# A change to a kernel

A Trainium2 kernel in raw Bass. Each change is traced through the code before it is run; then its result is given, and at the end why.

## The inputs

From the reference program:

~~~python
D_MODEL = 1024
BATCH = 1
SEQ = 256
DEPTH = 2
DEC_BATCH = 8
DEC_SEQ = 4
PAST_LEN = 2048
PAGE_SIZE = 128
CHUNK = 128
N_GROUPS_A = 8
D_A = 1024
GROUP_A = D_A // N_GROUPS_A
D_B = 1024
CONV_W = 3
D_PLE = 256
N_KEYS = 128
N_EXPERTS = N_KEYS * N_KEYS
PEER_HEADS = 8
D_QUERY = 256
D_HALF = D_QUERY // 2
TOPK = 16
PEER_BLOCK = 256
EPS = 1e-6
D_IN = 2 * D_A + 3 * D_B + 2 * D_MODEL
kernel_name = 'hybrid_gmlp_shortconv_peer_decoder_step'
_drawn_inputs = setup_inputs
def setup_inputs(seed: int = 0) -> dict:
    key = jax.random.key(seed)
    ks = jax.random.split(key, 32)
    f32 = jnp.float32
    nrm = lambda k, s, sc: (jax.random.normal(k, s, f32) * sc).astype(f32)
    gain = lambda k, s: 1.0 + 0.02 * jax.random.normal(k, s, f32)
    return {
        'x_prompt': nrm(ks[0], (BATCH, SEQ, D_MODEL), 1.0),
        'x_sample': nrm(ks[1], (DEC_BATCH, DEC_SEQ, D_MODEL), 1.0),
        'state_conv': nrm(ks[2], (DEPTH, DEC_BATCH, CONV_W - 1, D_B), 1.0),
        'p_prompt': nrm(ks[3], (DEPTH, BATCH, SEQ, D_PLE), 1.0),
        'p_sample': nrm(ks[4], (DEPTH, DEC_BATCH, DEC_SEQ, D_PLE), 1.0),
        'ln1': gain(ks[5], (DEPTH, D_MODEL)),
        'w_in': nrm(ks[6], (DEPTH, D_MODEL, D_IN), D_MODEL ** -0.5),
        'ln_v': gain(ks[7], (DEPTH, D_A)),
        'w_s': nrm(ks[8], (DEPTH, N_GROUPS_A, CHUNK, CHUNK), CHUNK ** -0.5),
        'b_s': gain(ks[9], (DEPTH, N_GROUPS_A, CHUNK)),
        'conv_w': nrm(ks[10], (DEPTH, CONV_W, D_B), CONV_W ** -0.5),
        'w_a': nrm(ks[11], (DEPTH, D_A, D_MODEL), D_A ** -0.5),
        'w_b': nrm(ks[12], (DEPTH, D_B, D_MODEL), D_B ** -0.5),
        'w_o': nrm(ks[13], (DEPTH, D_MODEL, D_MODEL), D_MODEL ** -0.5),
        'ln2': gain(ks[14], (DEPTH, D_MODEL)),
        'w_q': nrm(ks[15], (DEPTH, D_MODEL, PEER_HEADS * D_QUERY), D_MODEL ** -0.5),
        'k1': nrm(ks[16], (DEPTH, N_KEYS, D_HALF), D_HALF ** -0.5),
        'k2': nrm(ks[17], (DEPTH, N_KEYS, D_HALF), D_HALF ** -0.5),
        'u_tab': nrm(ks[18], (DEPTH, N_EXPERTS, D_MODEL), D_MODEL ** -0.5),
        'v_tab': nrm(ks[19], (DEPTH, N_EXPERTS, D_MODEL), PEER_HEADS ** -0.5),
        'ln3': gain(ks[20], (DEPTH, D_MODEL)),
        'w_pg': nrm(ks[21], (DEPTH, D_MODEL, D_MODEL), D_MODEL ** -0.5),
        'w_ple': nrm(ks[22], (DEPTH, D_PLE, D_MODEL), D_PLE ** -0.5),
        'ln_f': gain(ks[23], (D_MODEL,)),
    }
def setup_inputs(seed=0):
    import zlib
    import numpy as np
    out = dict(_drawn_inputs(seed))
    spreads = {}
    factors = {'ln3': 19.532, 'ln_f': 8.435}
    for name, (base, spread) in spreads.items():
        noise = np.random.default_rng([zlib.crc32(name.encode()), seed]).standard_normal(out[name].shape)
        drawn = base * np.exp(spread * noise) if base else spread * noise
        out[name] = __import__('jax').numpy.asarray(drawn.astype(out[name].dtype))
    for name, factor in factors.items():
        out[name] = (out[name] * factor).astype(out[name].dtype)
    return out
~~~

## The kernel

This version passes the check below. Parts that the changes do not touch are left out, as marked.

~~~python
import concourse.bass as bass
from concourse import mybir
from contextlib import ExitStack
P = 128
DEPTH = 2
D = 1024
C = D // P
SEQ, DEC_B, DEC_S = 256, 8, 4
DEC = DEC_B * DEC_S
T = SEQ + DEC
CHUNK = 128
GROUPS = 8
HEADS = 8
KEYS = 128
TOPK = 16
D_PLE = 256
CP = D_PLE // P
EPS = 1e-6
TILES = SEQ // P
PER_BLOCK = P // DEC
S_BLOCKS = HEADS // PER_BLOCK
BLOCKS = S_BLOCKS + TILES * HEADS
PAIRS = BLOCKS // 2
PICKS = S_BLOCKS * TOPK
RING = 3
N_EXPERTS = KEYS * KEYS
W_SCALE = 32768.0
W_TINY = 2.0 ** -24
EXT = 2 + SEQ + DEC_B * (2 + DEC_S)
SEGS = ["v", "u", "c", "x", "b", "ga", "gb"]
Q_A = 14
Q_B = 16
Q_O = 18
Q_Q = 20
Q_U = 24
Q_V = Q_U + KEYS // 4
Q_PLE = Q_V + KEYS // 4
Q_PG = Q_PLE + 1
QUADS = Q_PG + 2
UNITS = 4 * QUADS
U_MIX = 16
GROUP = 4
N_GROUPS = SEQ // GROUP
PER_QUAD = N_GROUPS // U_MIX
U_ONLY = 3
U_TOP = KEYS // 4 - U_ONLY - U_MIX
N_FINE = 4 * (U_TOP + U_ONLY)
LOWS = KEYS + 1
E_MIX = 4 * (U_TOP + U_ONLY)
EVACS = UNITS - KEYS - 2 * 4
NORMS = 4
SQUARES = 4 * C
V_BANK = [0, 1, 2, 3, 5, 6, 7, 4]
OUT_BANK = [4, 5, 6, 7, 2, 3, 4, 5]
PLE_BANK = [0, 0, 6, 2]
GATE_BANK = [0, 1, 2, 3, 5, 6, 7, 3]
PREPS = 8 * C + CP
T_OPS = 4 * C
HALF = KEYS // 8
X_UNITS = C * T // SEQ
X_UPS = 2 * C
F32 = mybir.dt.float32
F32R = mybir.dt.float32r
F16 = mybir.dt.float16
U32 = mybir.dt.uint32
ALU = mybir.AluOpType
ACT = mybir.ActivationFunctionType
AX = mybir.AxisListType
LOWEST = -3.0e38
def hybrid_trunk(nc, stream, u_rows, x_in, pe_in, conv_in, gains_in, ws_in, ws_blk_in, bias_in, keys_in,
                 y_out, conv_out, v_out):
    ctx = ExitStack()
    with ctx:
        def sb(name, shape, dt, where=ctx):
            return where.enter_context(nc.sbuf_tensor(name, shape, dt))
        def sem(name):
            return ctx.enter_context(nc.semaphore(name))
        raw = sb("raw", [P, 4, D], F32)
        w_hi = sb("w_hi", [P, 2, D], F32R)
        w_lo = sb("w_lo", [P, 2, D], F32R)
        h_hi = sb("h_hi", [P, C, T], F32R)
        h_lo = sb("h_lo", [P, C, T], F32R)
        gains = sb("gains", [P, DEPTH, 8, C], F32)
        iota = sb("iota", [P, P], F32)
        ident = sb("ident", [P, P], F32)
        ones = sb("ones", [P, P], F32)
        eps = sb("eps", [P, 1], F32)
        spare = sb("spare", [P, 1], F32)
        routeT = sb("routeT", [P, 4, SEQ], F32)
        one_hot = ExitStack()
        hot_a = sb("hot_a", [P, 3, GROUP, P], F16, one_hot)
        w_up = sb("w_up", [P, SEQ], F16, one_hot)
        one_hot.close()
        ring_c = sb("ring_c", [P, D], F32)
        pe_op = sb("pe_op", [P, CP, T], F32)
        fold = sb("fold", [P, DEC], F32)
        row_base = sb("row_base", [P, 2], F32)
        front = ExitStack()
        x = sb("x", [P, C, T], F32, front)
        z = sb("z", [P, 7 * C, T], F32, front)
# ... lines 101 to 111 left out
        after = sb("after", [P, C, 2 + 2 * DEC_B], F32, mixer)
# ... lines 113 to 125 left out
        mat = sb("mat", [P, KEYS, SEQ], F32)
        ring2 = sb("ring2", [P, 2, D], F32)
        opening = ExitStack()
        m_first = sb("m_first", [P, 2, SEQ], F32R, opening)
        opening.close()
        one_hot = ExitStack()
        hot_b = sb("hot_b", [P, 3, GROUP, P], F16, one_hot)
        one_hot.close()
        acc = sb("acc", [P, D], F32)
        xs = sb("xs", [P, D], F32)
        rows = sb("rows", [P, 2, PICKS], U32)
        expert = sb("expert", [P, PICKS], F32)
        share = sb("share", [P, PICKS], F32)
        act_s = sb("act_s", [P, PICKS], F32)
        total = sb("total", [P, BLOCKS], F32)
        def spaced(tensor, at, stride, n):
            rows = tensor[:, :, :].rearrange("p c t -> p (c t)")
            return [rows[:, at + k * stride:at + k * stride + SEQ] for k in range(n)]
        prompt_hi = [spaced(h_hi, 0, 288, C), spaced(h_hi, 8, 288, C)]
        prompt_lo = [spaced(h_lo, 0, 288, C), spaced(h_lo, 8, 288, C)]
        mixed_hi = [spaced(h_hi, 0, 256, 4), spaced(h_hi, 8, 256, 4)]
        mixed_lo = [spaced(h_lo, 0, 256, 4), spaced(h_lo, 8, 256, 4)]
        copies = ring2[:, 0, :].rearrange("p (c k) -> p c k", c=C)
        hots = [hot_a, hot_b]
        ring = [ring2[:, 0, :], ring2[:, 1, :], ring_c[:, :]]
        sq = ext[:, :, 0:T]
        v_sum = z[:, 2 * C:3 * C, :].rearrange("p c t -> p (c t)")[:, 0:TILES * D].rearrange("p (i n) -> p i n", i=TILES)
        keys = z[:, 2 * C, 0:2 * KEYS].rearrange("p (h k) -> p h k", h=2)
        cut = hit[:, 0:2, :, :].rearrange("p r (h a) b -> p (r h) (a b)", h=2)
        cand = hit[:, 2:4, :, :]
        cand2 = row[:, :, :].rearrange("p (r h) (a b) -> p r (h a) b", r=2, b=TOPK)
        ps = ctx.enter_context(nc.psum_tensor("ps", [P, 8, 512], F32))
        iota_ps = ps[:, 7, 0:P]
        share_ps = ps[:, 6, 0:SEQ]
        conv = z[:, 0:C + 1, :].rearrange("p c t -> p (c t)")[:, 0:C * EXT].rearrange("p (c n) -> p c n", c=C)
        def small(at, n):
            return ps[:, 6, at:at + n]
        bestf = small(0, 64).rearrange("p (h k) -> p h k", h=4)
        best2 = small(64, 64).rearrange("p (h k) -> p h k", h=4)
        pick2 = small(128, 64).bitcast(U32).rearrange("p (h k) -> p h k", h=4)
        pickf = small(192, 64).rearrange("p (h k) -> p h k", h=4)
        inverse = small(256, BLOCKS)
        x_keep = nc.dram_tensor("x_keep", (P, C * T), F32, kind="Internal").ap()
# ... lines 169 to 246 left out
        def flat(ap):
            return ap.rearrange("p a b -> p (a b)")
        def sample(ap):
            return ap.rearrange("p c (b s) -> p c b s", b=DEC_B)
        def unit_ap(tensor, k):
            return tensor[:, bass.ds(k, 1), :].rearrange("p o n -> p (o n)")
# ... lines 253 to 274 left out
        def _(pool):
            v_rows = stream.rearrange("k p n -> (k p) n")
            pool.iota(iota[:, :], [[1, P]], base=0, channel_multiplier=0,
                      allow_small_or_imprecise_dtypes=True).then_inc(const_pool, 1)
            pool.wait_ge(const_dve, 3)
            pool.affine_select(ident[:, :], ident[:, :], [[-1, P]], ALU.is_equal, 0.0, base=0,
                               channel_multiplier=1).then_inc(const_pool, 1)
            def sum_chunks(n, direct=0):
                acc = sq[:, 0, :]
                for k in range(1, C - direct):
                    pool.wait_ge(sq_ok, n + k + 1)
                    a = pool.tensor_tensor(acc, acc, sq[:, k, :], ALU.add)
                    if k < C - direct - 1:
                        pool.drain()
                a.then_inc(sum_ok, 1)
# ... lines 290 to 348 left out
                def lower(k, lo_col, hi_col):
                    return pool.tensor_tensor(w_lo[:, k % 2, lo_col:hi_col], raw[:, k, lo_col:hi_col],
                                              w_hi[:, k % 2, lo_col:hi_col].bitcast(F32), ALU.subtract)
# ... lines 352 to 357 left out
                def gather(k):
                    table, at = (u_rows, 0) if k < PICKS else (v_rows, 1)
                    if k >= RING:
                        pool.wait_ge(ring_used, L * (2 * PICKS) + (k - RING + 1))
                        pool.sem_inc(passed, 1)
                    pool.indirect_dma_start(ring[k % RING], None, table,
                                            bass.IndirectOffsetOnAxis(ap=rows[:, at, k % PICKS:k % PICKS + 1], axis=0)
                                            ).then_inc(ring_in[k % RING], 16)
# ... lines 366 to 369 left out
                def lower_unit(q, j):
                    pool.wait_ge(hi, L * UNITS + q * 4 + (j + 3))
                    lower((j + 2) % 4, 0, D // 2).then_inc(lo_half, 1)
                    lower((j + 2) % 4, D // 2, D).then_inc(lo, 1)
# ... lines 374 to 394 left out
        def _(act):
# ... lines 396 to 398 left out
            def squares(c):
                act.activation(sq[:, c, :], x[:, c, :], ACT.Square).then_inc(sq_ok, 1)
            act.activation(spare[:, :], eps[:, :], ACT.Copy)
            act.wait_ge(raw_in[0], 16)
            act.activation(w_hi[:, 0, :], raw[:, 0, :], ACT.Copy).then_inc(hi, 1)
            act.wait_ge(gains_got, 16)
            for c in range(C):
                act.wait_ge(x_got[c // 2], 16)
                act.activation(h_hi[:, c, :], x[:, c, :], ACT.Copy, scale=gains[:, 0, 0, c:c + 1]).then_inc(op_hi, 1)
            act.wait_ge(raw_in[1], 16)
            act.activation(w_hi[:, 1, :], raw[:, 1, :], ACT.Copy).then_inc(hi, 1)
            for c in range(C):
                squares(c)
            for L in range(DEPTH):
                q0 = L * QUADS
                u0 = L * UNITS
                def split(q, j):
                    act.wait_ge(raw_in[j], (q0 + q) * 16 + 16)
                    act.activation(w_hi[:, j % 2, :], raw[:, j, :], ACT.Copy).then_inc(hi, 1)
                def split_ple(j):
                    act.wait_ge(raw_in[j], (q0 + Q_PLE) * 16 + 16)
                    act.activation(w_hi[:, j % 2, 0:D // 2], raw[:, j, 0:D // 2], ACT.Copy).then_inc(hi, 1)
                def segment(q_first, quads, evacuate):
                    with act.Fori(0, quads) as i:
                        for j in range(4):
                            act.wait_ge(mm, u0 + i * 4 + (4 * q_first + j + 1))
                            evacuate(i, j).then_inc(evac, 1)
                            split(i + (q_first + (j + 2) // 4), (j + 2) % 4)
                def fine_segment(first, quads, beside=None):
                    with act.Fori(first, first + quads) as i:
                        for j in range(4):
                            k = (j + 2) % 4
                            act.wait_ge(mm_half, L * N_FINE + i * 4 + (j + 1))
                            act.wait_ge(raw_in[k], (q0 + i) * 16 + (16 * (Q_U + (j + 2) // 4) + 16))
                            act.activation(w_hi[:, k % 2, 0:D // 2], raw[:, k, 0:D // 2], ACT.Copy
                                           ).then_inc(hi_half, 1)
                            act.wait_ge(mm, u0 + i * 4 + (4 * Q_U + j + 1))
                            act.activation(w_hi[:, k % 2, D // 2:D], raw[:, k, D // 2:D], ACT.Copy
                                           ).then_inc(hi, 1)
                            act.activation(unit_ap(mat, i * 4 + j), ps[:, j, 0:SEQ], ACT.Gelu_apprx_tanh
                                           ).then_inc(evac, 1)
                            if beside is not None:
                                beside(i * 4 + j, j)
                def bring_table(func):
                    act.activation(spare[:, :], eps[:, :], func)
                def mean_root(n):
                    bring_table(ACT.Sqrt)
                    act.wait_ge(ss_ok, L * NORMS + n)
                    act.activation(root[:, :], ps[:, 4, 0:T], ACT.Sqrt, bias=eps[:, 0:1],
                                   scale=1.0 / D).then_inc(rt_ok, 1)
                def upper(dst, src, scale=1.0):
                    act.activation(dst, src, ACT.Copy, scale=scale).then_inc(op_hi, 1)
                def gain(kind, c):
                    return gains[:, :, :, :].rearrange("p l k c -> p (l k c)")[:, bass.ds(L * (8 * C) + kind * C + c, 1)]
                def emptied(n):
                    act.wait_ge(evac, L * EVACS + (n + 5))
                def to_z(first, func):
                    def evacuate(i, j):
                        return act.activation(unit_ap(z, i * 4 + (first + j)), ps[:, j, 0:T], func)
                    return evacuate
                def step(q, j):
                    act.wait_ge(mm, u0 + q * 4 + (j + 1))
                    split(q + (j + 2) // 4, (j + 2) % 4)
                def gelu(n):
                    emptied(n)
                    return act.activation(unit_ap(z, n), unit_ap(z, n), ACT.Gelu_apprx_tanh)
# ... lines 465 to 490 left out
                def to_rows(k):
                    act.wait_ge(tr_ok, L * 3 + (k + 1))
                    for half in range(2):
                        rows = P if k < 2 else DEC
                        a = act.activation(v_tok[0:rows, k, half * 512:half * 512 + 512],
                                           ps[0:rows, 4 + (2 * k + half) % 4, :], ACT.Copy)
                    a.then_inc(tok_ok, 1)
# ... lines 498 to 502 left out
                def mixed(c):
                    act.wait_ge(s_used, L * GROUPS + (c + 1))
                    upper(h_hi[:, c, :], z[:, 8 + c, :])
                def first_tap(c):
                    if c == C - 1:
                        act.wait_ge(op_lo, L * PREPS + (2 * C + 1))
                        act.sem_inc(passed, 1)
                    act.wait_ge(cx_ok, L * C + (c + 1))
                    act.activation(conv[:, c, 0:EXT - 2], ext[:, c, 0:EXT - 2], ACT.Copy, scale=taps[:, 0, c:c + 1]
                                   ).then_inc(tap_ok[0], 1)
# ... lines 513 to 570 left out
                def one_tiles(e, n):
                    return act.activation(mat[:, bass.ds(e, n), :].rearrange("p o t -> p (o t)"),
                                          ones[:, 0:1].to_broadcast([P, n * SEQ]), ACT.Copy)
# ... lines 574 to 582 left out
                def low_halves(g, b, of):
                    act.wait_ge(hot_up, L * N_GROUPS + g + 1)
                    for t in of:
                        act.activation(hots[b][:, 2, t, :], hots[b][:, 0, t, :], ACT.Copy,
                                       scale=routeT[:, 3, bass.ds(g * GROUP + t, 1)]).then_inc(hot_low, 1)
                def mixing_gelu(j):
                    act.activation(ps[:, j, 0:SEQ], ps[:, j, 0:SEQ], ACT.Gelu_apprx_tanh).then_inc(au_ok, 1)
                def mat_upper(e, j):
                    act.activation(mixed_hi[L][j], unit_ap(mat, e), ACT.Copy).then_inc(m_hi, 1)
                def rest_of_ones(u, j):
                    if j == 2:
                        act.wait_ge(rT_in, L + 1)
                        low_halves(0, 0, range(GROUP))
                    one_tiles((u - (E_MIX - 4)) * below + E_MIX, below)
# ... lines 597 to 618 left out
                act.sem_inc(passed, 1)
                def expert_quads(first, last):
                    with act.Fori(first, last) as i:
                        for j in range(4):
                            k = (j + 2) % 4
                            act.wait_ge(v_half, L * KEYS + i * 4 + (j + 1))
                            act.wait_ge(raw_in[k], (q0 + i) * 16 + (16 * (Q_V + (j + 2) // 4) + 16))
                            act.activation(w_hi[:, k % 2, 0:D // 2], raw[:, k, 0:D // 2], ACT.Copy).then_inc(v_hi, 1)
                            mat_upper(i * 4 + (j + 3), (j + 3) % 4)
                            act.wait_ge(mm, u0 + i * 4 + (4 * Q_V + j + 1))
                            act.activation(w_hi[:, k % 2, D // 2:D], raw[:, k, D // 2:D], ACT.Copy).then_inc(hi, 1)
                expert_quads(0, HALF)
                act.wait_ge(dots_ok, L + 1)
# ... lines 632 to 636 left out
                def unit_done(q, j):
                    act.wait_ge(mm, u0 + (q * 4 + j + 1))
                def keep_sum(tile, half):
                    act.activation(v_sum[:, tile, half * 512:half * 512 + 512], ps[:, 4 + 2 * tile + half, :], ACT.Copy,
                                   scale=1.0 / W_SCALE).then_inc(sum_act, 1)
                for j in range(2):
                    act.wait_ge(v_half, L * KEYS + (KEYS - 3 + j))
                    act.wait_ge(raw_in[j + 2], (q0 + Q_PLE) * 16)
                    act.activation(w_hi[:, j, 0:D // 2], raw[:, j + 2, 0:D // 2], ACT.Copy).then_inc(v_hi, 1)
                    if j == 0:
                        mat_upper(KEYS - 1, 3)
                    unit_done(Q_PLE - 1, j)
                    act.activation(w_hi[:, j, D // 2:D], raw[:, j + 2, D // 2:D], ACT.Copy).then_inc(hi, 1)
                unit_done(Q_PLE - 1, 2)
                split_ple(0)
# ... lines 652 to 658 left out
                def gained(c):
                    act.wait_ge(x_up, L * X_UPS + (C + c + 1))
                    upper(b_hi[:, c, :], x[:, c, :], gain(3, c))
                def keep_ple(j):
                    for k in range(2):
                        a = act.activation(z[:, 2 * j + k, :], ps[:, PLE_BANK[j] + k, 0:T], ACT.Copy)
                    a.then_inc(evac, 1)
                def gate_upper(j):
                    act.wait_ge(raw_in[j], (q0 + Q_PG) * 16 + 16)
                    act.activation(w_hi[:, j, D // 2:D], raw[:, j, D // 2:D], ACT.Copy).then_inc(part_hi, 1)
                def gate_rest(j):
                    unit_done(Q_PLE, j + 2)
                    act.activation(w_hi[:, j, 0:D // 2], raw[:, j, 0:D // 2], ACT.Copy).then_inc(hi, 1)
                unit_done(Q_PLE, 0)
                split_ple(2)
# ... lines 674 to 691 left out
                def sigmoid(c):
                    act.wait_ge(scaled, L * C + (c + 1))
                    act.activation(ps[:, GATE_BANK[c], 0:T], ps[:, GATE_BANK[c], 0:T], ACT.Sigmoid).then_inc(sig, 1)
                def next_operand(c):
                    act.wait_ge(x_up, L * X_UPS + (2 * C + c + 1))
                    if L < DEPTH - 1:
                        upper(h_hi[:, c, :], x[:, c, :], gain(7, c))
                    squares(c)
# ... lines 700 to 724 left out
        def _(dve):
# ... lines 726 to 732 left out
            def first_lower(j):
                dve.wait_ge(hi, j + 1)
                dve.tensor_tensor(w_lo[:, j, :], raw[:, j, :], w_hi[:, j, :].bitcast(F32),
                                  ALU.subtract).then_inc(lo, 1)
# ... lines 737 to 752 left out
            for L in range(DEPTH):
                u0 = L * UNITS
                def split(q, j):
                    dve.wait_ge(hi, u0 + q * 4 + (j + 1))
                    dve.tensor_tensor(w_lo[:, j % 2, :], raw[:, j, :], w_hi[:, j % 2, :].bitcast(F32),
                                      ALU.subtract).then_inc(lo, 1)
                def ahead(q, j):
                    split(q + (j + 2) // 4, (j + 2) % 4)
                def segment(q_first, quads):
                    dve.sem_inc(passed, 1)
                    with dve.Fori(0, quads) as i:
                        for j in range(4):
                            ahead(i + q_first, j)
                def gain(kind, c):
                    return gains[:, :, :, :].rearrange("p l k c -> p (l k c)")[:, bass.ds(L * (8 * C) + kind * C + c, 1)]
                def evacuated(quads):
                    dve.wait_ge(evac, L * EVACS + (4 + 4 * quads))
                def inverse_root(n):
                    dve.wait_ge(rt_ok, L * NORMS + n)
                    dve.reciprocal(root[:, :], root[:, :])
                    dve.drain()
                def normalised(kind, c, src):
                    dve.scalar_tensor_tensor(out=unit_ap(t_op, c), in0=unit_ap(src, c), scalar=gain(kind, c),
                                             in1=root[:, :], op0=ALU.mult, op1=ALU.mult).then_inc(t_ok, 1)
                def lower(n, c, hi_of, lo_of, src):
                    dve.wait_ge(op_hi, L * PREPS + n + 1)
                    dve.tensor_tensor(unit_ap(lo_of, c), unit_ap(src, c), unit_ap(hi_of, c).bitcast(F32),
                                      ALU.subtract).then_inc(op_lo, 1)
                def lower_scaled(n, c, kind, hi_of, lo_of):
                    dve.wait_ge(op_hi, L * PREPS + n + 1)
                    dve.scalar_tensor_tensor(out=lo_of[:, c, :], in0=x[:, c, :], scalar=gain(kind, c),
                                             in1=hi_of[:, c, :].bitcast(F32), op0=ALU.mult, op1=ALU.subtract
                                             ).then_inc(op_lo, 1)
                def evacuate(q, j, dst, factor):
                    dve.wait_ge(mm, u0 + q * 4 + (j + 1))
                    dve.tensor_tensor(dst, ps[:, j, 0:T], factor, ALU.mult).then_inc(evac, 1)
                def first_v(n):
                    dve.wait_ge(mm, u0 + (n + 1))
                    dve.tensor_tensor(z[:, n, :], ps[:, V_BANK[n], 0:T], root[:, :], ALU.mult).then_inc(evac, 1)
# ... lines 792 to 820 left out
                def biased(g):
                    dve.wait_ge(s_ok, L * GROUPS + (g + 1))
                    dve.tensor_tensor(ps[:, 4 + g % 4, 0:T], ps[:, 4 + g % 4, 0:T], bias[:, g, :],
                                      ALU.add).then_inc(s_sum, 1)
                def spatial(g):
                    dve.wait_ge(s_sum, L * GROUPS + (g + 1))
                    dve.tensor_tensor(z[:, 8 + g, :], ps[:, 4 + g % 4, 0:T], z[:, 8 + g, :],
                                      ALU.mult).then_inc(s_used, 1)
                def mixed_lower(c):
                    dve.wait_ge(op_hi, L * PREPS + (2 * C + c + 1))
                    dve.tensor_tensor(h_lo[:, c, :], z[:, 8 + c, :], h_hi[:, c, :].bitcast(F32),
                                      ALU.subtract).then_inc(op_lo, 1)
                def tap(k, c):
                    dve.wait_ge(tap_ok[k - 1], L * C + (c + 1))
                    dve.scalar_tensor_tensor(out=conv[:, c, 0:EXT - 2], in0=ext[:, c, k:EXT - 2 + k],
                                             scalar=taps[:, k, c:c + 1], in1=conv[:, c, 0:EXT - 2],
                                             op0=ALU.mult, op1=ALU.add).then_inc(tap_ok[k], 1)
                def conv_gate(c):
                    dve.wait_ge(tap_ok[2], L * C + (c + 1))
                    dve.tensor_tensor(z[:, 32 + c, 0:SEQ], z[:, 32 + c, 0:SEQ], conv[:, c, 0:SEQ], ALU.mult)
                    dve.tensor_tensor(sample(z[:, 32:40, SEQ:T])[:, c, :, :], sample(z[:, 32:40, SEQ:T])[:, c, :, :],
                                      sample(conv[:, :, 2 + SEQ:EXT])[:, c, :, 0:DEC_S], ALU.mult).then_inc(conv_ok, 1)
# ... lines 843 to 1009 left out
                def matches(g, b):
                    grid = [P, 2, GROUP, P]
                    dve.tensor_tensor(hots[b][:, 0:2, :, :], iota_ps.unsqueeze(1).unsqueeze(1).to_broadcast(grid),
                                      routeT[:, 0:2, bass.ds(g * GROUP, GROUP)].unsqueeze(3).to_broadcast(grid),
                                      ALU.is_equal).then_inc(hot_eq, 1)
                def shared(g, b):
                    dve.wait_ge(hot_eq, L * N_GROUPS + g + 1)
                    dve.tensor_tensor(hots[b][:, 0, :, :], hots[b][:, 0, :, :],
                                      share_ps[:, bass.ds(g * GROUP, GROUP)].unsqueeze(2).to_broadcast([P, GROUP, P]),
                                      ALU.mult).then_inc(hot_up, 1)
                def spread(i, last=False):
                    for k in range(PER_QUAD):
                        g = i * PER_QUAD + k
# ... lines 1023 to 1030 left out
                        if not (last and k == PER_QUAD - 1):
                            dve.wait_ge(au_ok, L * (4 * U_MIX) + i * 4 + (k + 1))
                            dve.wait_ge(g_used, L * N_GROUPS + g + 3)
                            tile = unit_ap(mat, i * 4 + (E_MIX + k))
                            dve.tensor_tensor(tile, tile, ps[:, k, 0:SEQ], ALU.mult).then_inc(evac, 1)
                dve.wait_ge(iota_ok, L + 1)
                dve.sem_inc(passed, 1)
# ... lines 1038 to 1048 left out
                def last_tile():
                    dve.wait_ge(au_ok, (L + 1) * (4 * U_MIX))
                    dve.wait_ge(g_used, (L + 1) * N_GROUPS + 2)
                    tile = mat[:, KEYS - 1, :]
                    dve.tensor_tensor(tile, tile, ps[:, 3, 0:SEQ], ALU.mult).then_inc(evac, 1)
                def mat_lower(e, j):
                    dve.wait_ge(m_hi, L * KEYS + e + 1)
                    dve.tensor_tensor(mixed_lo[L][j], unit_ap(mat, e), mixed_hi[L][j].bitcast(F32),
                                      ALU.subtract).then_inc(m_lo, 1)
# ... lines 1058 to 1068 left out
                def lower_half(u, half, ready, done):
                    k = (u + 2) % 4
                    at = half * (D // 2)
                    ready()
                    dve.tensor_tensor(w_lo[:, k % 2, at:at + D // 2], raw[:, k, at:at + D // 2],
                                      w_hi[:, k % 2, at:at + D // 2].bitcast(F32), ALU.subtract).then_inc(done, 1)
                def first_half(u):
                    lower_half(u, 0, lambda: dve.wait_ge(v_hi, L * (KEYS - 2) + (u + 1)), v_lo)
                def second_half(u):
                    lower_half(u, 1, lambda: dve.wait_ge(hi, u0 + (4 * Q_V + u + 3)), lo)
                def landed(k):
                    before = (2 * PICKS - k % RING + RING - 1) // RING
                    dve.wait_ge(ring_in[k % RING], L * (16 * before) + 16 * (k // RING + 1))
                def dot(k):
                    landed(k)
                    dve.tensor_tensor_reduce(out=ring[k % RING], in0=ring[k % RING], in1=xs[:, :], scale=1.0,
                                             scalar=0.0, op0=ALU.mult, op1=ALU.add, accum_out=act_s[:, k:k + 1]
                                             ).then_inc(ring_used, 1)
                def weighted(k):
                    landed(k)
                    w = act_s[:, k - PICKS:k - PICKS + 1]
                    if k == PICKS:
                        dve.tensor_scalar(acc[:, :], ring[k % RING], w, None, ALU.mult).then_inc(ring_used, 1)
                    else:
                        dve.wait_ge(ring_used, L * (2 * PICKS) + k)
                        dve.scalar_tensor_tensor(out=acc[:, :], in0=ring[k % RING], scalar=w, in1=acc[:, :],
                                                 op0=ALU.mult, op1=ALU.add).then_inc(ring_used, 1)
# ... lines 1096 to 1115 left out
                def ahead_ple(j):
                    dve.wait_ge(hi, u0 + (4 * Q_PLE + j + 1))
                    dve.tensor_tensor(w_lo[:, j % 2, 0:D // 2], raw[:, j, 0:D // 2],
                                      w_hi[:, j % 2, 0:D // 2].bitcast(F32), ALU.subtract).then_inc(lo, 1)
                def add_experts(c):
                    dve.wait_ge(turned, L * C + (c + 1))
                    dve.tensor_tensor(x[:, c, :], x[:, c, :], ps[:, OUT_BANK[c], 0:T], ALU.add).then_inc(x_up, 1)
                def ple_lower(c):
                    lower_scaled(7 * C + CP + c, c, 3, b_hi, b_lo)
# ... lines 1125 to 1147 left out
                def gate_lower(j):
                    dve.wait_ge(part_hi, L * 2 + (j + 1))
                    dve.tensor_tensor(w_lo[:, j, D // 2:D], raw[:, j, D // 2:D],
                                      w_hi[:, j, D // 2:D].bitcast(F32), ALU.subtract)
                    dve.wait_ge(hi, u0 + (4 * Q_PG + j + 1))
                    dve.tensor_tensor(w_lo[:, j, 0:D // 2], raw[:, j, 0:D // 2],
                                      w_hi[:, j, 0:D // 2].bitcast(F32), ALU.subtract).then_inc(lo, 1)
                ahead_ple(3)
                add_experts(6)
# ... lines 1157 to 1169 left out
                def scale(c):
                    dve.wait_ge(mm, u0 + (Q_PG * 4 + c + 1))
                    dve.tensor_tensor(ps[:, GATE_BANK[c], 0:T], ps[:, GATE_BANK[c], 0:T], root[:, :], ALU.mult).then_inc(scaled, 1)
                def gate(c):
                    dve.wait_ge(sig, L * C + (c + 1))
                    dve.tensor_tensor(ps[:, GATE_BANK[c], 0:T], ps[:, GATE_BANK[c], 0:T], z[:, c, :], ALU.mult).then_inc(plus, 1)
                def add_gated(c):
                    dve.wait_ge(plus, L * C + (c + 1))
                    dve.tensor_tensor(x[:, c, :], x[:, c, :], ps[:, GATE_BANK[c], 0:T], ALU.add).then_inc(x_up, 1)
                def next_lower(c):
                    if L < DEPTH - 1:
                        lower_scaled(8 * C + CP + c, c, 7, h_hi, h_lo)
                ahead(Q_PG, 0)
                ahead(Q_PG, 1)
# ... lines 1184 to 1223 left out
        def _(pe):
            pe.wait_ge(const_dve, 3)
            pe.wait_ge(const_pool, 2)
            def sum_squares(n, direct=0):
                pe.wait_ge(sum_ok, n)
                m = pe.matmul(ps[:, 4, 0:T], ones[:, :], sq[:, 0, :], start=True, stop=(direct == 0))
                if direct:
                    pe.wait_ge(sq_ok, n * C)
                for c in range(C - direct, C):
                    m = pe.matmul(ps[:, 4, 0:T], ones[:, :], sq[:, c, :], start=False, stop=(c == C - 1))
                m.then_inc(ss_ok, 1)
            for L in range(DEPTH):
                u0 = L * UNITS
                e0 = L * EVACS
                def with_upper(out, j, col, rhs_hi, rhs_lo, first):
                    wh = w_hi[:, j % 2, col:col + P]
                    pe.matmul(out, wh, rhs_hi, start=first, stop=False)
                    pe.matmul(out, wh, rhs_lo, start=False, stop=False)
                def with_lower(out, j, col, rhs_hi, last):
                    return pe.matmul(out, w_lo[:, j % 2, col:col + P], rhs_hi, start=False, stop=last)
                def all_chunks(out, q, j, a_hi, a_lo):
                    for c in range(C):
                        with_upper(out, j, c * P, a_hi[:, c, :], a_lo[:, c, :], c == 0)
                    pe.wait_ge(lo, u0 + q * 4 + (j + 1))
                    for c in range(C):
                        m = with_lower(out, j, c * P, a_hi[:, c, :], c == C - 1)
                    m.then_inc(mm, 1)
                def unit(q, j, evac_q, a_hi, a_lo):
                    pe.wait_ge(hi, u0 + q * 4 + (j + 1))
                    pe.wait_ge(evac, e0 + evac_q * 4 + (j + 1))
                    all_chunks(ps[:, j, 0:T], q, j, a_hi, a_lo)
                def segment(q_first, quads, a_hi=h_hi, a_lo=h_lo, skipped=0):
                    pe.sem_inc(passed, 1)
                    with pe.Fori(0, quads) as i:
                        for j in range(4):
                            unit(i + q_first, j, i + (q_first - skipped), a_hi, a_lo)
                def operand(n):
                    pe.wait_ge(op_lo, L * PREPS + n)
                def first_unit(q, n, a_hi, a_lo):
                    out = ps[:, 0, 0:T]
                    deferred = C - 2 if q else 1
                    for c in range(deferred):
                        operand(n + c + 1)
                        with_upper(out, 0, c * P, a_hi[:, c, :], a_lo[:, c, :], c == 0)
                    pe.wait_ge(lo, u0 + (q * 4 + 1))
                    for c in range(deferred):
                        with_lower(out, 0, c * P, a_hi[:, c, :], False)
                    for c in range(deferred, C):
                        operand(n + c + 1)
                        with_upper(out, 0, c * P, a_hi[:, c, :], a_lo[:, c, :], False)
                        m = with_lower(out, 0, c * P, a_hi[:, c, :], c == C - 1)
                    m.then_inc(mm, 1)
                def first_quad(q, n, skipped=0, a_hi=h_hi, a_lo=h_lo, squares=None,
                               until=(0, 0, 0, 0), squares_at=1, direct=0, after=0):
                    for j in range(after, 4):
# ... lines 1279 to 1281 left out
                        if q == 0:
                            pe.wait_ge(x_up, L * X_UPS + (j + 1 if j < 3 else C))
                        else:
                            pe.wait_ge(evac, e0 + ((q - skipped) * 4 + j + 1))
                        if j == 0:
                            first_unit(q, n, a_hi, a_lo)
                        else:
                            all_chunks(ps[:, j, 0:T], q, j, a_hi, a_lo)
                        if j == squares_at and squares is not None:
                            sum_squares(L * NORMS + squares, direct)
                def unit_pair():
                    for chunks in (range(5), range(5, C)):
                        for j in range(2):
                            pe.wait_ge(hi, u0 + (j + 1))
                            pe.wait_ge(x_up, L * X_UPS + (j + 1))
                            for c in chunks:
                                if j == 0:
                                    operand(c + 1)
                                with_upper(ps[:, j, 0:T], j, c * P, h_hi[:, c, :], h_lo[:, c, :], c == 0)
                            pe.wait_ge(lo, u0 + (j + 1))
                            for c in chunks:
                                m = with_lower(ps[:, j, 0:T], j, c * P, h_hi[:, c, :], c == C - 1)
                            if chunks[-1] == C - 1:
                                m.then_inc(mm, 1)
                if L:
                    unit_pair()
                first_quad(0, 0, squares=1, squares_at=2, after=2 if L else 0)
                for j in range(4):
                    pe.wait_ge(hi, u0 + (4 + j + 1))
                    if j == 3:
                        pe.wait_ge(evac, e0 + 5)
                    all_chunks(ps[:, V_BANK[4 + j], 0:T], 1, j, h_hi, h_lo)
                segment(2, 2)
                first_quad(4, C, a_hi=b_hi, a_lo=b_lo, squares=2)
                segment(5, 1, b_hi, b_lo)
                pe.wait_ge(t_ok, L * T_OPS + 2 * C)
                def turn_rows(k):
                    n = P if k < 2 else DEC
                    if k == 2:
                        pe.wait_ge(tok_ok, L * 3 + 1)
                    for c in range(C):
                        m = pe.transpose(ps[0:n, 4 + (2 * k + c // 4) % 4, c % 4 * P:c % 4 * P + P],
                                         t_op[:, c, k * P:k * P + n], ident[:, :])
                    m.then_inc(tr_ok, 1)
# ... lines 1326 to 1332 left out
                def spatial(g):
                    if g >= 4:
                        pe.wait_ge(s_used, L * GROUPS + (g - 3))
                    out = ps[:, 4 + g % 4, 0:T]
                    for k in range(2):
                        pe.matmul(out[:, k * P:k * P + P], v_tok[:, k, g * P:g * P + P], ws[:, g, :],
                                  start=True, stop=True)
                    pe.matmul(out[:, SEQ:T], v_tok[0:DEC, 2, g * P:g * P + P], ws_blk[:, g, :],
                              start=True, stop=True).then_inc(s_ok, 1)
                for u in range(8):
                    unit(8 + u // 4, u % 4, 8 + u // 4, b_hi, b_lo)
# ... lines 1344 to 1360 left out
                for r in range(BLOCKS):
# ... lines 1362 to 1364 left out
                    for half in range(2):
                        at = r % 2 * 2 * KEYS + half * KEYS
                        if r < S_BLOCKS:
                            for b in range(PER_BLOCK):
                                m = pe.matmul(ps[b * DEC:b * DEC + DEC, 6 + g % 2, at:at + KEYS],
                                              z[:, 2 * (r * PER_BLOCK + b) + half, SEQ:T], keys[:, half, :],
                                              start=True, stop=True)
                        else:
                            tile, head = (r - S_BLOCKS) // HEADS, (r - S_BLOCKS) % HEADS
                            m = pe.matmul(ps[:, 6 + g % 2, at:at + KEYS],
                                          z[:, 2 * head + half, tile * P:tile * P + P], keys[:, half, :],
                                          start=True, stop=True)
                    if r % 2:
                        m.then_inc(sc_ok, 1)
                operand(7 * C)
                def fine_segment(first, quads):
                    pe.sem_inc(passed, 1)
                    with pe.Fori(first, first + quads) as i:
                        for j in range(4):
                            out = ps[:, j, 0:SEQ]
                            pe.wait_ge(evac, e0 + i * 4 + (4 * Q_U + j + 1))
                            pe.wait_ge(hi, u0 + i * 4 + (4 * Q_U + j + 1))
                            for c in range(C):
                                with_upper(out, j, c * P, prompt_hi[L][c], prompt_lo[L][c], c == 0)
                            pe.wait_ge(lo_half, L * LOWS + i * 4 + (j + 1))
                            for c in range(C // 2):
                                m = with_lower(out, j, c * P, prompt_hi[L][c], False)
                            m.then_inc(mm_half, 1)
                            pe.wait_ge(lo, u0 + i * 4 + (4 * Q_U + j + 1))
                            for c in range(C // 2, C):
                                m = with_lower(out, j, c * P, prompt_hi[L][c], c == C - 1)
                            m.then_inc(mm, 1)
                fine_segment(0, U_TOP + 1)
                pe.wait_ge(rt_w, L + 1)
                for k in range(3):
                    for tile in range(TILES):
                        r = S_BLOCKS + tile * HEADS
                        m = pe.transpose(ps[:, 4 + k, tile * P:tile * P + P],
                                         route[:, k, r:r + HEADS, :].rearrange("p r k -> p (r k)"), ident[:, :])
                m.then_inc(rT_ok, 1)
                fine_segment(U_TOP + 1, U_ONLY - 1)
                def group(i, k):
                    pe.wait_ge(g_used, L * N_GROUPS + i * PER_QUAD + (k + 1))
                    b = hots[k % 2]
                    for t in range(GROUP):
                        pe.wait_ge(hot_low, (L * N_GROUPS + i * PER_QUAD) * GROUP + (k * GROUP + t + 1))
                        out = ps[:, 4 + k % 2, t * P:t * P + P]
                        pe.matmul(out, b[:, 1, t, :], b[:, 0, t, :], start=True, stop=False)
                        m = pe.matmul(out, b[:, 1, t, :], b[:, 2, t, :], start=False, stop=True)
                    m.then_inc(g_ok, 1)
                def mixing_quad(i, group_behind):
                    for j in range(4):
                        out = ps[:, j, 0:SEQ]
                        pe.wait_ge(evac, e0 + i * 4 + (4 * (Q_U + U_TOP + U_ONLY) + j + 1))
                        pe.wait_ge(hi, u0 + i * 4 + (4 * (Q_U + U_TOP + U_ONLY) + j + 1))
                        for c in range(C):
                            with_upper(out, j, c * P, prompt_hi[L][c], prompt_lo[L][c], c == 0)
                            if group_behind[j] == c + 1:
                                group(i, j)
                        for c in range(C):
                            if c == 0:
                                pe.wait_ge(lo_half, L * LOWS + i * 4 + (N_FINE + j + 1))
                            if c == C // 2:
                                pe.wait_ge(lo, u0 + i * 4 + (4 * (Q_U + U_TOP + U_ONLY) + j + 1))
                            m = with_lower(out, j, c * P, prompt_hi[L][c], c == C - 1)
                            if c == C - 1:
                                m.then_inc(mm, 1)
                            if group_behind[j] == C + c + 1:
                                group(i, j)
                with pe.Fori(0, U_MIX - 1) as i:
                    mixing_quad(i, [2 * C] * 4)
                mixing_quad(U_MIX - 1, [13, 10, 8, 6])
                def expert_unit(q, j, e, first=False, last=False):
                    pe.wait_ge(m_lo, L * KEYS + e + 1)
                    for half in range(2):
                        if half == 0:
                            pe.wait_ge(v_lo, L * KEYS + e + 1)
                        else:
                            pe.wait_ge(lo, u0 + q * 4 + (j + 1))
                        for tile in range(TILES):
                            at = slice(tile * P, tile * P + P)
                            m_up = m_first[:, 0, at] if first else mixed_hi[L][j][:, at]
                            m_low = m_first[:, 1, at] if first else mixed_lo[L][j][:, at]
                            out = ps[:, 4 + 2 * tile + half, :]
                            wh = w_hi[:, j % 2, half * 512:half * 512 + 512]
                            wl = w_lo[:, j % 2, half * 512:half * 512 + 512]
                            pe.matmul(out, m_up, wh, start=first, stop=False)
                            pe.matmul(out, m_up, wl, start=False, stop=False)
                            m = pe.matmul(out, m_low, wh, start=False, stop=last)
                        if half == 0:
                            m.then_inc(v_half, 1)
                    m.then_inc(mm, 1)
                for j in range(4):
                    expert_unit(Q_V, j, j, first=(j == 0))
                with pe.Fori(1, KEYS // 4 - 1) as i:
                    for j in range(4):
                        expert_unit(i + Q_V, j, i * 4 + j)
                for j in range(4):
                    expert_unit(Q_PLE - 1, j, KEYS - 4 + j, last=(j == 3))
                def ple_unit(j):
                    pe.wait_ge(hi, u0 + (4 * Q_PLE + j + 1))
                    for k in range(2):
                        for c in range(CP):
                            with_upper(ps[:, PLE_BANK[j] + k, 0:T], j, (k * CP + c) * P,
                                       h_hi[:, 4 + c, :], h_lo[:, 4 + c, :], c == 0)
                    pe.wait_ge(lo, u0 + (4 * Q_PLE + j + 1))
                    for k in range(2):
                        for c in range(CP):
                            m = with_lower(ps[:, PLE_BANK[j] + k, 0:T], j, (k * CP + c) * P,
                                           h_hi[:, 4 + c, :], c == CP - 1)
                    m.then_inc(mm, 1)
                def ple_kept(j):
                    pe.wait_ge(evac, e0 + (4 * (Q_PLE - KEYS // 4) + j + 5))
                def turn(c):
                    out = ps[:, OUT_BANK[c], :]
                    for tile in range(TILES):
                        pe.transpose(out[:, tile * P:tile * P + P], v_sum[:, tile, c * P:c * P + P], ident[:, :])
                    pe.matmul(out[:, SEQ:T], acc[:, c * P:c * P + P], fold[:, :], start=True, stop=True
                              ).then_inc(turned, 1)
                operand(7 * C + CP)
# ... lines 1485 to 1512 left out
def kernel(x_prompt, x_sample, state_conv, p_prompt, p_sample, ln1, w_in, ln_v, w_s, b_s, conv_w, w_a, w_b,
# ... lines 1514 to 1517 left out
    def lay(a):
        return np.ascontiguousarray(np.asarray(a))
    def tiles(w):
        w = np.asarray(w)
        k, n = w.shape
        return w.reshape(k // P, P, n // P, P).transpose(2, 1, 0, 3).reshape(n // P, P, k)
# ... lines 1524 to 1543 left out
    def tokens(prompt, sample):
        f = prompt.shape[-1]
        a = np.concatenate([np.asarray(prompt).reshape(SEQ, f), np.asarray(sample).reshape(DEC, f)])
        return lay(a.T.reshape(f // P, P, T).transpose(1, 0, 2))
    def per_feature(a):
        return np.asarray(a).reshape(C, P).T
    gains = np.empty((P, DEPTH, 8, C), np.float32)
    for l in range(DEPTH):
        for n, g in enumerate((ln1[l], ln_v[l], ln2[l], ln3[l], conv_w[l, 0], conv_w[l, 1], conv_w[l, 2],
                              ln1[l + 1] if l + 1 < DEPTH else ln_f)):
            gains[:, l, n, :] = per_feature(g)
    wsT = np.asarray(w_s).transpose(0, 3, 1, 2)
# ... lines 1556 to 1572 left out
    ins = [nc.dram_tensor(n, a.shape, F32, kind="ExternalInput").ap() for n, a in arrays.items()]
    shapes = {"y_out": (P, C, T), "conv_out": (DEPTH, P, C, 2 + 2 * DEC_B),
              "v_out": (DEPTH, P, C, DEC)}
    outs = [nc.dram_tensor(n, sh, F32, kind="ExternalOutput").ap() for n, sh in shapes.items()]
# ... lines 1577 to 1579 left out
    after = got["conv_out"]
# ... lines 1581 to 1585 left out
~~~

## The check

Each version is built for the chip and then run in the instruction-level simulator with its race detector on. The run must end, and the outputs must be finite and agree with the reference within bounds. A version can fail by a data race, a semaphore race, a deadlock, NaN or inf, wrong values, a read of memory that it has not written, or a refusal by the build. The simulator fills memory that was never written with NaN and refuses most reads of bytes that still belong to an earlier tile. The race detector takes semaphore waits and drains, with what follows from them, as order. Queue order serves between TensorE's matmuls and transposes, except in the row-tile case below; on another engine it does not order a compute instruction's write after an earlier compute instruction's read, whatever the distance. It also counts as data races, when nothing orders them, two engines on one PSUM bank and 32-partition quadrant, reads included; two matmuls from different row tiles of one tiling mode into one bank and quadrant; and two Pool instructions in which different Q7 cores both read or both write the same 16 partitions, the cores being counted from each operand's start partition. A wait on an engine's compute instruction covers its earlier compute instructions. Most reads of SBUF or PSUM bytes last written under another tensor's name are refused, padding included.

## Change 1, to the kernel above

~~~diff
--- before.py
+++ after.py
@@ -78,8 +78,9 @@
         raw = sb("raw", [P, 4, D], F32)
         w_hi = sb("w_hi", [P, 2, D], F32R)
         w_lo = sb("w_lo", [P, 2, D], F32R)
-        h_hi = sb("h_hi", [P, C, T], F32R)
-        h_lo = sb("h_lo", [P, C, T], F32R)
+        h_both = sb("h_both", [P, 2, C * T], F32R)
+        h_hi = h_both[:, 0, :].rearrange("p (c t) -> p c t", c=C)
+        h_lo = h_both[:, 1, :].rearrange("p (c t) -> p c t", c=C)
         gains = sb("gains", [P, DEPTH, 8, C], F32)
         iota = sb("iota", [P, P], F32)
         ident = sb("ident", [P, P], F32)
@@ -141,10 +142,12 @@
         def spaced(tensor, at, stride, n):
             rows = tensor[:, :, :].rearrange("p c t -> p (c t)")
             return [rows[:, at + k * stride:at + k * stride + SEQ] for k in range(n)]
-        prompt_hi = [spaced(h_hi, 0, 288, C), spaced(h_hi, 8, 288, C)]
-        prompt_lo = [spaced(h_lo, 0, 288, C), spaced(h_lo, 8, 288, C)]
-        mixed_hi = [spaced(h_hi, 0, 256, 4), spaced(h_hi, 8, 256, 4)]
-        mixed_lo = [spaced(h_lo, 0, 256, 4), spaced(h_lo, 8, 256, 4)]
+        prompt_hi = [spaced(h_hi, 0, 288, C), spaced(h_hi, 0, 256, C)]
+        prompt_lo = [spaced(h_lo, 0, 288, C), spaced(h_lo, 0, 256, C)]
+        both_parts = [[h_both[:, :, k * 288:k * 288 + SEQ] for k in range(C)],
+                      [h_both[:, :, k * 256:k * 256 + SEQ] for k in range(C)]]
+        mixed_hi = [spaced(h_hi, 0, 256, 4), spaced(h_hi, 0, 256, 4)]
+        mixed_lo = [spaced(h_lo, 0, 256, 4), spaced(h_lo, 0, 256, 4)]
         copies = ring2[:, 0, :].rearrange("p (c k) -> p c k", c=C)
         hots = [hot_a, hot_b]
         ring = [ring2[:, 0, :], ring2[:, 1, :], ring_c[:, :]]
@@ -1239,6 +1242,14 @@
                     wh = w_hi[:, j % 2, col:col + P]
                     pe.matmul(out, wh, rhs_hi, start=first, stop=False)
                     pe.matmul(out, wh, rhs_lo, start=False, stop=False)
+                def with_both_parts(out, j, c):
+                    wh = w_hi[:, j % 2, c * P:c * P + P]
+                    if c == 0:
+                        pe.matmul(out, wh, prompt_hi[L][c], start=True, stop=False)
+                        pe.matmul(out, wh, prompt_lo[L][c], start=False, stop=False)
+                    else:
+                        pe.matmul(out.unsqueeze(1).to_broadcast([P, 2, SEQ]), wh, both_parts[L][c],
+                                  start=False, stop=False)
                 def with_lower(out, j, col, rhs_hi, last):
                     return pe.matmul(out, w_lo[:, j % 2, col:col + P], rhs_hi, start=False, stop=last)
                 def all_chunks(out, q, j, a_hi, a_lo):
@@ -1385,7 +1396,7 @@
                             pe.wait_ge(evac, e0 + i * 4 + (4 * Q_U + j + 1))
                             pe.wait_ge(hi, u0 + i * 4 + (4 * Q_U + j + 1))
                             for c in range(C):
-                                with_upper(out, j, c * P, prompt_hi[L][c], prompt_lo[L][c], c == 0)
+                                with_both_parts(out, j, c)
                             pe.wait_ge(lo_half, L * LOWS + i * 4 + (j + 1))
                             for c in range(C // 2):
                                 m = with_lower(out, j, c * P, prompt_hi[L][c], False)
@@ -1418,7 +1429,7 @@
                         pe.wait_ge(evac, e0 + i * 4 + (4 * (Q_U + U_TOP + U_ONLY) + j + 1))
                         pe.wait_ge(hi, u0 + i * 4 + (4 * (Q_U + U_TOP + U_ONLY) + j + 1))
                         for c in range(C):
-                            with_upper(out, j, c * P, prompt_hi[L][c], prompt_lo[L][c], c == 0)
+                            with_both_parts(out, j, c)
                             if group_behind[j] == c + 1:
                                 group(i, j)
                         for c in range(C):
~~~

### Trace

1. Hunks in order.
 - Hunk 1: `h_hi` and `h_lo`, two tensors of [128, 8, 288] F32R, become halves of one tensor `h_both` [128, 2, 2304]. The old names become access patterns on it.
 - Hunk 2: layer 1's `prompt_hi`/`prompt_lo` go from offset 8, stride 288 to offset 0, stride 256. Layer 1's `mixed_hi`/`mixed_lo` go from offset 8 to 0. `both_parts[L][k]` is new, shape [128, 2, 256].
 - Hunk 3: `with_both_parts` is new. For c = 0 it issues two matmuls; for c >= 1 one matmul with 512 moving columns and an output that repeats 256 PSUM columns.
 - Hunks 4 and 5: `fine_segment` and `mixing_quad` call it instead of `with_upper`. Banks 0 to 3 (`ps[:, j, 0:SEQ]`) are written. No semaphore line changes.

2. Space and names. C * T = 8 * 288 = 2304 elements. The old pair took 2 * 2304 * 4 = 18432 bytes per partition, and `h_both` takes 2 * 2304 * 4 = 18432. Growth is zero. Every printed write and read of `h_hi` or `h_lo` now carries the name `h_both` together, so no read through these views crosses to another tensor's name.

3. Do the old uses still work on an access pattern instead of a tensor? `spaced` does `tensor[:, :, :].rearrange("p c t -> p (c t)")`; c steps 288 and t steps 1, so the merge is contiguous and gives 2304 elements. `unit_ap(hi_of, c)` slices with `bass.ds` and then rearranges; the passing code slices a rearranged pattern with `bass.ds` in `gain`. `h_hi[:, c, :].bitcast(F32)` is a bitcast of a sliced pattern, the same kind of object before and after. Nothing printed uses an attribute belonging only to the handle.

4. Are the new slices within bounds?
 - Layer 0: k = 0 reads 0..256, k = 3 reads 864..1120, k = 7 reads 2016..2272, in both halves.
 - Layer 1: k = 0 reads 0..256, k = 3 reads 768..1024, k = 7 reads 1792..2048. All are below 2304.
 - The half step is 2304 elements, inside the tensor's row of 4608, and dim 0 alone carries the partitions. The Trainium skill's rule on later dims running past the row is therefore met.

5. Does `both_parts[L][c]` name the bytes of `prompt_hi[L][c]` and `prompt_lo[L][c]`? For layer 0, c = 5: 1440..1696 in half 0 is `prompt_hi[0][5]`, and in half 1 is `prompt_lo[0][5]`. For layer 1, c = 5: 1280..1536 against `spaced(h_hi, 0, 256, C)[5]` = 1280..1536. They agree. `with_lower` still uses `prompt_hi[L][c]`, so it takes the same bytes as well.

6. Who writes the prompt operands? The writer is in lines left out; the diff shows no hunk there. The PE waits `operand(7 * C)` before the first fine segment, which orders all 7C low-part preparations ahead. The merged matmul needs hi and lo together at c = 1, where the old code read hi and then lo with no wait between. No wait was lost. That the hidden writer uses `prompt_hi[L][c]` cannot be read here; the L-indexed lists serve that purpose.

7. Can stride 256 in layer 1 make neighbours collide? Chunk c is c*256..c*256+256, so chunks are disjoint from each other. Against the old 288 view, prompt chunk 7 (1792..2048) touches `h_hi[:, 6, :]` (1728..2016) and `h_hi[:, 7, :]`. A collision would need a use of the 288 layout still open while the prompt parts are being written, gated chunk by chunk. The printed PE units read all eight chunks in every unit, so an earlier operand becomes free as a whole when its last unit finishes. The gating line for the prompt writes is left out; this stays a small residual risk.

8. Does `mixed` at offset 0 in layer 1 disturb another reader? It covers 0..1024. The PLE operand is `h_hi[:, 4 + c, :]`, 1152..1728, so it stays disjoint. Layer 0 already runs `mixed` at 0..1024 beside that same operand. Prompt chunks 0 to 3 now share exactly those bytes, while unit 0 of the expert product uses `m_first`. The waits that free the prompt operand are in left-out lines, but every mixing unit reads all chunks, up to its last `with_lower`, so one completion of the last unit frees them together.

9. Is the 512-column matmul legal? The moving operand is [128, 2, 256] = 512 elements, the limit the Trainium skill's TensorE page gives for all dtypes. The output pattern counts 512 columns but addresses only columns 0..255 of bank j, one bank. Shapes are [128, 2, 256] on both sides. K = 128 and M = 128, so the row and column tile are unchanged.

10. What does a PSUM output that names each column twice compute? Bank j = 0, c = 0: `start=True` clears the bits and writes hi, setting the bits of columns 0..255. The lo matmul with `start=False` then adds. At c = 1 every addressed bit is set, so columns 0..255 get W*hi and the second pass over the same columns gets W*lo, both as adds. The Trainium skill's PSUM page states accumulation element by element where the bit is set, which gives old + W*hi + W*lo. Had `start=True` been on such a matmul, the second pass could overwrite the first; c = 0 is kept apart, which closes that.

11. Could the repeat lose an add, as with a DMA that names an element twice? That warning is for DMA. For TensorE the columns stream one after another, and a column returns 256 columns later. The Trainium skill does not say how an output step of 0 is treated, neither by the hardware nor by the build. If the simulator gathered the old values for the whole instruction first, the hi products of c = 1..7 would vanish and the values would be plainly wrong. If it follows the element rule of step 10, the sum is right. This is the main doubt.

12. Neighbours on the PE. In `mixing_quad`, with `group_behind` = [13, 10, 8, 6] in the last quad, `group` runs after c = 7 for j = 2 and after c = 5 for j = 3. It writes banks 4 and 5 with `start=True`, so the zero region there is another bank and bits in banks 2 and 3 stay set. The next c = 6 matmul for j = 3 still adds.

13. Counts. `mm_half`, `mm` and the `lo_half` waits hang on `with_lower`, which is untouched: one `mm_half` and one `mm` per fine unit, one `mm` per mixing unit. `with_both_parts` increments nothing, as `with_upper` did. The last matmul, `c == C - 1`, still carries `stop`. No wait loses its increment.

14. Bank conflicts. ACT reads `ps[:, j, 0:SEQ]` after `mm`, and the PE re-enters bank j after `evac`; the merged matmul sits between the same two waits. One instruction writing a column twice is not two engines, and all its rows belong to one row tile.

15. Weighing. No printed line gives a race, a lost count, an overrun or a stale name. The riskiest new access is the repeated output in `with_both_parts`, closed by `start=False` on set bits after the separate c = 0 pair. What remains is the handling of the zero output step (wrong values or a refusal) and the hidden prompt writer in layer 1. The forecast is a pass.

Verdict before the run: it passes the check (chance of passing: 69 in 100).

### Result

The version was refused by the build.

~~~text
AssertionError: Matmult output 0 (ps): the access pattern [[4096, 128], [0, 2], [1, 256]] ([step, count] pairs, steps in elements) names some elements more than once. No semaphore wait can go between two writes of one instruction, and bass does not define which of them stays (an accumulating DMA loses additions). Name each element once, or split the instruction into several, each waiting for the one before to complete.
  line 1226, in hybrid_trunk: @block.tensor
  line 1408, in _: fine_segment(0, U_TOP + 1)
  line 1399, in fine_segment: with_both_parts(out, j, c)
  line 1251, in with_both_parts: pe.matmul(out.unsqueeze(1).to_broadcast([P, 2, SEQ]), wh, both_parts[L][c],
~~~

## Why change 1 failed

Another version passed the same check. Against the failing version (the hunks that bear on the fault; 5 others are left out):

~~~diff
--- before.py
+++ after.py
@@ -1242,14 +1242,6 @@
                     wh = w_hi[:, j % 2, col:col + P]
                     pe.matmul(out, wh, rhs_hi, start=first, stop=False)
                     pe.matmul(out, wh, rhs_lo, start=False, stop=False)
-                def with_both_parts(out, j, c):
-                    wh = w_hi[:, j % 2, c * P:c * P + P]
-                    if c == 0:
-                        pe.matmul(out, wh, prompt_hi[L][c], start=True, stop=False)
-                        pe.matmul(out, wh, prompt_lo[L][c], start=False, stop=False)
-                    else:
-                        pe.matmul(out.unsqueeze(1).to_broadcast([P, 2, SEQ]), wh, both_parts[L][c],
-                                  start=False, stop=False)
                 def with_lower(out, j, col, rhs_hi, last):
                     return pe.matmul(out, w_lo[:, j % 2, col:col + P], rhs_hi, start=False, stop=last)
                 def all_chunks(out, q, j, a_hi, a_lo):
@@ -1396,13 +1388,13 @@
                             pe.wait_ge(evac, e0 + i * 4 + (4 * Q_U + j + 1))
                             pe.wait_ge(hi, u0 + i * 4 + (4 * Q_U + j + 1))
                             for c in range(C):
-                                with_both_parts(out, j, c)
+                                with_upper(out, j, c * P, prompt_hi[L][c], prompt_lo[L][c], c == 0)
                             pe.wait_ge(lo_half, L * LOWS + i * 4 + (j + 1))
-                            for c in range(C // 2):
+                            for c in PAIRED[0:C // 2]:
                                 m = with_lower(out, j, c * P, prompt_hi[L][c], False)
                             m.then_inc(mm_half, 1)
                             pe.wait_ge(lo, u0 + i * 4 + (4 * Q_U + j + 1))
-                            for c in range(C // 2, C):
+                            for c in PAIRED[C // 2:C]:
                                 m = with_lower(out, j, c * P, prompt_hi[L][c], c == C - 1)
                             m.then_inc(mm, 1)
                 fine_segment(0, U_TOP + 1)
@@ -1429,7 +1421,7 @@
                         pe.wait_ge(evac, e0 + i * 4 + (4 * (Q_U + U_TOP + U_ONLY) + j + 1))
                         pe.wait_ge(hi, u0 + i * 4 + (4 * (Q_U + U_TOP + U_ONLY) + j + 1))
                         for c in range(C):
-                            with_both_parts(out, j, c)
+                            with_upper(out, j, c * P, prompt_hi[L][c], prompt_lo[L][c], c == 0)
                             if group_behind[j] == c + 1:
                                 group(i, j)
                         for c in range(C):
~~~

The cause is `pe.matmul(out.unsqueeze(1).to_broadcast([P, 2, SEQ]), wh, both_parts[L][c], start=False, stop=False)`. `out` is `ps[:, j, 0:SEQ]`. Broadcasting it adds a dimension of step 0 and count 2, so the output pattern is `[[4096, 128], [0, 2], [1, 256]]`: a row of 8 * 512 = 4096 elements, then 256 columns named twice.

The deciding rule comes from the message: the output of this matmul may name no element more than once, since no semaphore wait can go between two writes of one instruction. The DMA page gives the kindred rule for DMA destinations.

The assertion falls while the instruction is being created, in the first `fine_segment(0, U_TOP + 1)`, at the first `c` that takes the `else` branch, which is `c` = 1. The pair for `c == 0` has plain outputs and raises nothing.

The repair deletes `with_both_parts` and restores `with_upper(out, j, c * P, prompt_hi[L][c], prompt_lo[L][c], c == 0)` in both callers. Each matmul then names each column once, which cures the fault rather than silencing the check. In the passing kernel the same two-matmul form protected these lines.

The build refuses this version, so there is no program and nothing reaches a chip.

The trace in hindsight. Step 11 went wrong. It asked the right question, whether a repeated output is sound, then set the DMA warning aside with "That warning is for DMA." It went on to "the Trainium skill does not say how an output step of 0 is treated", and step 15 turned that gap into a forecast of a pass, although it named "a refusal" as a remaining possibility.

Step 9 counted 512 moving columns, one bank and matching shapes, but never wrote out the output pattern as step and count pairs. `out.unsqueeze(1).to_broadcast([P, 2, SEQ])` gives step 0, count 2 on a written operand.

Step 10's argument from set bits assumes that the two passes act one after another inside one instruction. No run shows that. Step 15 therefore calls the access "closed by `start=False` on set bits" without a line or rule that closes it.

Step 7's "The printed PE units read all eight chunks in every unit" is too wide: `ple_unit` reads only `h_hi[:, 4 + c, :]` and `h_lo[:, 4 + c, :]` for `c in range(CP)`, two chunks of each. This has no part in the refusal.

The offsets in steps 4 and 5 and the bytes in step 2 recount correctly.

To carry over. When a change merges two accumulating matmuls by broadcasting the output, write the output pattern as step and count pairs: a step of 0 with a count above 1 on that matmul output is refused by the build, whatever the accumulation bits would do.
